# A change to a kernel

A Trainium2 kernel in raw Bass. Each change is traced through the code before it is run; then its result is given, and at the end why.

## The inputs

From the reference program:

~~~python
D_MODEL = 1024
BATCH = 1
SEQ = 256
DEPTH = 2
GRID_W = 64
CTX_LEN = 256
EPS = 1e-6
FOURIER_HEADS = 4
FOURIER_HEAD_DIM = D_MODEL // 8
FOURIER_WIDTH = FOURIER_HEADS * FOURIER_HEAD_DIM
HEAD_DIM = 64
N_Q_HEADS = (D_MODEL // 2) // HEAD_DIM
N_KV_HEADS = 2
GQA_GROUP = N_Q_HEADS // N_KV_HEADS
ATTN_WIDTH = N_Q_HEADS * HEAD_DIM
KV_WIDTH = N_KV_HEADS * HEAD_DIM
Q_END = FOURIER_WIDTH + ATTN_WIDTH
IN_WIDTH = Q_END + 2 * KV_WIDTH
MIX_WIDTH = FOURIER_WIDTH + ATTN_WIDTH
WINDOW = 128
BLOCK = 128
ROPE_THETA = 10000.0
POOL_WINDOWS = (2, 4, 8, 16)
POOL_GROUP = D_MODEL // len(POOL_WINDOWS)
FFN_HIDDEN = ((-(-8 * D_MODEL // 3)) + 255) // 256 * 256
N_EVEN = (DEPTH + 1) // 2
N_ODD = DEPTH // 2
DEPTH_2 = 1
DN_HEADS = 8
DN_HEAD_DIM = 128
DN_W = DN_HEADS * DN_HEAD_DIM
DN_CONV = 4
DN_CHUNK = 64
NSA_HEADS = 16
NSA_GROUPS = 4
NSA_REP = NSA_HEADS // NSA_GROUPS
NSA_HEAD_DIM = 64
NSA_W = NSA_HEADS * NSA_HEAD_DIM
NSA_KV_W = NSA_GROUPS * NSA_HEAD_DIM
NEG = -1e30
def setup_inputs(seed=0):
    out = dict(first_inputs(seed))
    for name, value in second_inputs(seed + 1).items():
        if name != "x":
            out[name + "_2"] = value
    return out
def setup_inputs(seed=0):
    import zlib
    import numpy as np
    out = dict(_drawn_inputs(seed))
    spreads = {}
    factors = {'ctx': 2.927,
     'norm_mix_g': 3.026,
     'attn_sink': 64.0,
     'norm_mix_2': 4.391,
     'dn_out_norm_2': 8.0,
     'nsa_q_norm_2': 8.0,
     'nsa_k_norm_cmp_2': 200.0,
     'nsa_k_norm_slc_2': 92.262,
     'nsa_k_norm_win_2': 34.4,
     'cmp_pos_k_2': 8.0,
     'cmp_pos_v_2': 29.736,
     'norm_mlp_2': 12.586}
    for name, (base, spread) in spreads.items():
        noise = np.random.default_rng([zlib.crc32(name.encode()), seed]).standard_normal(out[name].shape)
        drawn = base * np.exp(spread * noise) if base else spread * noise
        out[name] = __import__('jax').numpy.asarray(drawn.astype(out[name].dtype))
    for name, factor in factors.items():
        out[name] = (out[name] * factor).astype(out[name].dtype)
    return out
~~~

## The kernel

This version passes the check below. Parts that the changes do not touch are left out, as marked.

~~~python
from contextlib import ExitStack
import numpy as np
import concourse.bass as bass
from concourse import mybir
F32 = mybir.dt.float32
F32R = mybir.dt.float32r
ALU = mybir.AluOpType
ACT = mybir.ActivationFunctionType
AX = mybir.AxisListType.X
D = 1024
T = 256
KT = 8
EPS = 1e-6
# ... lines 14 to 27 left out
    def add(name, n, size=SLOT, split=True, first=0):
# ... lines 29 to 96 left out
class Mark:
# ... lines 98 to 101 left out
    def up(self, *steps):
        self.n += 1
        for s in steps:
            assert self.value.setdefault(s, self.n) == self.n, s
        return self.sem, 1
    def note(self, step):
        assert self.value.setdefault(step, self.n) == self.n, step
    def now(self):
        return self.sem, self.n
    def at(self, *step):
        step = step[0] if len(step) == 1 else step
        return self.sem, self.value[step] if self.counted else 0
# ... lines 114 to 116 left out
    def wait_ge(self, sem, value):
        if self.seen.get(id(sem), 0) < value:
            self.seen[id(sem)] = value
            self.eng.wait_ge(sem, value)
# ... lines 121 to 129 left out
    def take(self, *until):
        i = self.n % self.count
        self.n += 1
        before, self.until[i] = self.until[i], until
        return i, before
# ... lines 135 to 175 left out
    def take(self, name, ahead=AHEAD):
        n = self.unit
        c, o, size = UNITS[n]
        assert PLAN[c][0] == name, (name, PLAN[c])
        if o == 0:
            assert c == self.chunk, (name, c, self.chunk)
            self.chunk += 1
        self.unit += 1
        new = self.split_to(n)
        for k in range(n + 1, min(n + ahead + 1, len(UNITS))):
            if k >= self.split:
                if self.uheld[k % NUNIT] or not self.may_load(UNITS[k][0]):
                    break
                new += self.split_to(k)
        self.fetch()
        return n, new
# ... lines 192 to 199 left out
    slot_of, earlier = [], []
# ... lines 201 to 209 left out
LOADS = [SLOT_OF[:c + 1].count(s) for c, s in enumerate(SLOT_OF)]
UNITS = [(c, o, min(UNIT, size - o)) for c, (_, _, size, split) in enumerate(PLAN) if split
# ... lines 212 to 214 left out
for _n, (_c, _o, _size) in enumerate(UNITS):
    FIRST_UNIT.setdefault(_c, _n)
    LAST_UNIT[_c] = _n
PAIRS0 = [(j, t) for j in range(4) for t in range(2)]
N0 = len(PAIRS0)
# ... lines 220 to 225 stand in the diff
def region(c):
    return sum(c >= EXTRA[k][0] for k in (1, 2))
def program(nc, a):
    ctx = ExitStack()
    with ctx:
        area = [ctx]
        def sb(name, shape, dt=F32):
            return area[-1].enter_context(nc.sbuf_tensor("sb_" + name, shape, dt))
# ... lines 234 to 239 left out
        bank = [ctx.enter_context(nc.psum_tensor(f"bank{i}", [128, 512], F32)) for i in range(8)]
        RG, RO, RA = (0, 1, 2), (3, 7), (4, 5, 6)
        RGS, RAS = (0, 1), (2, 4, 5, 6)
# ... lines 243 to 255 left out
        sq = sb("sq", [128, KT, T])
# ... lines 257 to 264 left out
        more = [None, None, None]
# ... lines 266 to 269 left out
        more[0] = sb("more0", [128, 2, SLOT])
# ... lines 271 to 293 left out
        more[1] = sb("more", [128, NEXTRA, SLOT])
# ... lines 295 to 299 left out
        vtm = sb("vtm", [128, 8, 2, 128])
        qk = sb("qk", [128, 16, T])
# ... lines 302 to 304 left out
        beta = sb("beta", [128, 2, 8])
        gg = sb("gg", [128, 2, 8])
        ea = sb("ea", [128, 8])
        gate = sb("gate", [128, 2, 48])
# ... lines 309 to 319 stand in the diff
        ptc = sb("ptc", [128, 4, 2, 128])
        csts = sb("cst", [128, 2, 3, 16])
        scope()
# ... lines 323 to 348 left out
        more[2] = sb("more2", [128, NEXTRA, SLOT])
# ... lines 350 to 358 left out
        def flat(ap):
            return ap.rearrange("p a t -> p (a t)")
# ... lines 361 to 370 left out
        def lo_done(n):
            return lo_dve.at(n)
        ones, ident, blk = K("ones"), K("ident"), K("blk")
# ... lines 374 to 380 stand in the diff
        Mq = flat(R1[:, 0:12, :]).rearrange("p (h c) -> p h c", h=8)
        Wc = flat(R1[:, 12:16, :]).rearrange("p (h c) -> p h c", h=8)
        Wb = flat(R1[:, 16:24, :]).rearrange("p (n c) -> p n c", n=16)
        XY = flat(qk[:, 0:8, :]).rearrange("p (n z c i) -> p n z c i", n=4, z=2, c=4)
        Ys = flat(qk[:, 8:16, :]).rearrange("p (n c) -> p n c", n=16)
        Wl = flat(sq[:, 0:4, :]).rearrange("p (n c) -> p n c", n=16)
        us = qk[:, 0:8, :].rearrange("p h (t d) -> p h t d", t=2)
        sq3 = R1[:, 16:22, :].rearrange("p (n e) t -> p n (e t)", n=3)
# ... lines 389 to 395 left out
        def ps_of(step):
            return bank[bank_of.get(step, 0)]
# ... lines 398 to 401 left out
        def tensor_program(te):
            P, F = Waiter(te), Flow()
            turn, until_of = {}, {}
            def take(of, step, *until):
                b = of[turn.get(of, 0) % len(of)]
                turn[of] = turn.get(of, 0) + 1
                for mark, s in until_of.get(b, ()):
                    P.wait_ge(*mark.at(s))
                until_of[b] = until
                bank_of[step] = b
                return bank[b]
# ... lines 413 to 425 left out
            def mean_square(norm, k):
                if k == 0:
                    take(RA, ("ms", norm), (dve, ("var", norm)))
                P.wait_ge(*act.at("sq", norm, k))
# ... lines 430 to 696 left out
            def cmp_scores(t):
                for u in range(2):
                    ps = take(RA, ("cs", t, u), (dve, ("cs", t, u)))
                    for aa in range(2):
                        for r in range(4):
                            n = aa * 4 + r
                            P.wait_ge(*dve.at("nq", n))
# ... lines 704 to 713 left out
            def ns_scores(i):
# ... lines 715 to 717 left out
                P.wait_ge(*dve.at("nq", n))
                P.wait_ge(*dve.at("nq", 8 + 2 * e + aa))
# ... lines 720 to 753 left out
            def values2(e):
                two = [take(RG, ("vsw", e, t), (act, ("vsw", e, t))) for t in range(2)]
                for k in range(KT):
# ... lines 757 to 761 left out
                    for t in range(2):
                        q = slice(t * 128, (t + 1) * 128)
# ... lines 764 to 792 left out
            def attn_tail(i):
                if 0 <= i - 2 < N2:
                    ns_turn(i - 2)
# ... lines 796 to 823 stand in the diff
            f2_later(25)
            pe.note("f2")
            def fill_z(j):
                u, _ = F.take("f3")
# ... lines 828 to 843 left out
            def decay(hd):
                ps = take(RA, ("decay", hd), (act, ("decay", hd)))
                P.wait_ge(*dve.at("rg", hd))
                r = rg[:, hd % 2, :]
                te.matmul(ps[:, 0:T], K("mgt"), r[:, 0:T], start=True, stop=False, skip_group_check=True)
                te.matmul(ps[:, 128:T], ones, r[:, T:384], start=False, stop=True, skip_group_check=True)
# ... lines 850 to 856 stand in the diff
                ps = take(RG, ("kkp", hd), (dve, ("W", hd)))
                te.matmul(ps[:, 0:T], kT_[:, 0:128], kT_, start=True, stop=True)
                te.matmul(ps[:, T:384], kT_[:, 128:T], kT_[:, 128:T], start=True, stop=True).then_inc(*pe.up(("kkp", hd)))
# ... lines 860 to 866 left out
            def level_first(n):
                P.wait_ge(*pool.at("mask", 0, n))
                ps = take(RA, ("first", n), (dve, ("X", 0, n)))
                for c in range(4):
                    for p in HALVES:
                        end = te.matmul(ps[p, c * 64:(c + 1) * 64], Wl[p, 4 * n + c, :], ident[p, p], start=True, stop=True)
                end.then_inc(*pe.up(("first", n)))
            def level_up(lv, n):
                ps = take(RA, ("lup", lv, n), (act, ("M", lv, n)))
                P.wait_ge(*dve.at("X", lv - 1, n))
                if lv < 6:
                    P.wait_ge(*pool.at("mask", lv, n))
                    for c in range(4):
                        for p in HALVES:
# ... lines 881 to 912 left out
            for t in range(2):
                for g in range(2):
                    ps = take(RA, ("u", t, g), (dve, ("u", t, g)))
                    for c in range(4):
# ... lines 917 to 919 left out
                        P.wait_ge(*act.at("vt", 16 + hd))
                        if t:
                            P.wait_ge(*dve.at("v2", g))
                        end = te.matmul(ps[:, c * 128:(c + 1) * 128], Ys[:, 2 * hd + t, :], vtm[:, hd, t, :], start=True, stop=True)
                    end.then_inc(*pe.up(("u", t, g)))
                fill()
                if t == 0:
                    for g in range(2):
                        ps = take(RA, ("wu", g), (dve, ("v2", g)))
# ... lines 929 to 934 left out
            for p2 in range(4):
                ps = take(RG, ("od", p2), (dve, ("od", p2)))
                for e in range(2):
                    hd = 2 * p2 + e
                    P.wait_ge(*dve.at("u", 1, hd // 4))
                    P.wait_ge(*dve.at("Mq", hd))
                    te.matmul(ps[:, e * T:(e + 1) * T], us[:, hd, 0, :], Mq[:, hd, 0:T], start=True, stop=False, skip_group_check=True)
# ... lines 942 to 949 stand in the diff
                gated("gd", j, odh, odl, "od_", RG)
            pe.note(("x", "mix2"))
            for j in range(8):
# ... lines 953 to 965 left out
            for j in range(8):
                ps = take(RG, ("mdown", j), (dve, ("out", j)))
                for k in range(NH2):
# ... lines 969 to 973 left out
                    c = slice((n % 8) * 128, (n % 8 + 1) * 128)
# ... lines 975 to 980 left out
        def scalar_program(sc):
# ... lines 982 to 989 left out
            def split(units):
                for n in units:
# ... lines 992 to 995 left out
                    sc.activation(hi, x, ACT.Copy).then_inc(*hi_done.up(n))
# ... lines 997 to 1000 left out
            def square(norm, k, src, landed_, free):
                if k == 0:
                    A.wait_ge(s_con0, 16)
                    sc.activation(warm[:, :], ones[:, 0:1], ACT.Sqrt).then_inc(*act.up())
# ... lines 1005 to 1007 left out
                sc.activation(sq[:, k, :], src[:, k, :], ACT.Square).then_inc(*act.up(("sq", norm, k)))
            def deviation(norm, r):
                A.wait_ge(*dve.at("var", norm))
                sc.activation(r[:, :], r[:, :], ACT.Sqrt).then_inc(*act.up(("sd", norm)))
            def upper(norm, shift, hi, free=None):
                if free:
                    A.wait_ge(*pe.at(free))
                for k in range(KT):
# ... lines 1016 to 1019 left out
                    else:
                        sc.activation(hi[:, k, :], r, ACT.Copy).then_inc(*act.up(("xh", norm, k)))
# ... lines 1022 to 1035 left out
            for e in range(2):
                A.wait_ge(*pe.at("ada0", 3))
                sc.activation(fTrow[:, e * 512:(e + 1) * 512], ps_of(("row", e))[0:2, :], ACT.Copy).then_inc(*act.up(("row", e)))
# ... lines 1039 to 1044 left out
            def turned_raw(n):
                A.wait_ge(*pe.at("q", n))
                sc.activation(temp(("qraw", n), (dve, ("rotated", n)), (dve, ("q", n))), ps_of(("q", n))[:, 0:T], ACT.Copy).then_inc(*act.up(("qraw", n)))
# ... lines 1048 to 1053 left out
            for j in range(4):
                weights("mixin")
                A.wait_ge(*pe.at("f", j))
                sc.activation(fT[:, j, :], ps_of(("f", j))[:, 0:T], ACT.Copy).then_inc(*act.up(("f", j)))
# ... lines 1058 to 1062 left out
            sc.activation(kT[:, 1, :], ps_of("kc")[:, 0:T], ACT.Copy).then_inc(*act.up("kc"))
            weights("mixin")
            for e in range(2):
                for t in range(2):
                    A.wait_ge(*pe.at("v", e, t))
                    sc.activation(v0[:, e, t, :], ps_of(("v", e, t))[:, 0:128], ACT.Copy).then_inc(*act.up(("v", e, t)))
            c_dft = F.raw("dft")
            for i in range(N0 + 3):
                if i < N0:
                    j, t = PAIRS0[i]
                    A.wait_ge(*dve.at("nmax", i))
                    for u in range(2):
                        hd, n = j + 4 * u, 2 * i + u
                        pr = SBs[:, i % 4, u, :]
                        sc.activation(pr, pr, ACT.Exp, bias=st[:, 16 + n:17 + n], accum_out=st[:, 32 + n:33 + n]).then_inc(*act.up())
                        sc.activation(st[:, 48 + n:49 + n], C("sink", hd, hd + 1), ACT.Exp, bias=st[:, 16 + n:17 + n]).then_inc(*act.up(("e", i, u)))
                if 0 <= i - 1 < 4:
                    A.wait_ge(*pe.at("fo", i - 1))
                    sc.activation(ah[:, i - 1, :], ps_of(("fo", i - 1))[:, 0:T], ACT.Copy).then_inc(*act.up(("ah", i - 1)))
                    if i == 4:
                        F.used(c_dft)
                if i < 4:
                    for t in range(2):
                        A.wait_ge(*pe.at("g", i, t))
                        sc.activation(temp(("g", i, t), (pe, ("fo", i))), ps_of(("g", i, t))[:, 0:T], ACT.Copy).then_inc(*act.up(("g", i, t)))
                if 0 <= i - 2 < N0:
# ... lines 1089 to 1092 left out
                    for u in range(2):
                        A.wait_ge(*pe.at("pt", i - 2, u))
                        sc.activation(PTs[:, (i - 2) % 2, u, :], ps_of(("pt", i - 2, u))[:, :], ACT.Copy).then_inc(*act.up(("pt", i - 2, u)))
                if 0 <= i - 3 < N0:
                    j, t = PAIRS0[i - 3]
                    if t == 1:
                        A.wait_ge(*pe.at("pv", i - 3))
                        sc.activation(ah[:, 4 + j, :], ps_of(("o", j))[:, 0:T], ACT.Copy).then_inc(*act.up(("ah", 4 + j)))
# ... lines 1101 to 1106 left out
            def swiglu(layer, norm, after, free):
# ... lines 1108 to 1114 left out
                def store(j):
# ... lines 1116 to 1119 left out
                    sc.activation(hh[:, j, :], ta_of(("silu", layer, j)), ACT.Copy).then_inc(*act.up(("hh", layer, j)))
# ... lines 1121 to 1142 left out
            for g in range(4):
                if g % 2 == 0:
                    weights("poolw", 1)
                for t in range(2):
                    A.wait_ge(*pe.at("z", g, t))
                    sc.activation(z8[:, 2 * g + t, :], ps_of(("z", g, t))[:, 0:T], ACT.Copy).then_inc(*act.up(("z", g, t)))
# ... lines 1149 to 1164 left out
            sc.activation(beta[:, :, :], gt[:, :, 0:8], ACT.Tanh, scale=0.5).then_inc(*act.up("beta"))
            sc.activation(gate[:, :, :], gt[:, :, 16:64], ACT.Tanh, scale=0.5).then_inc(*act.up("gate"))
            A.wait_ge(*dve.at("dt"))
            sc.activation(gw[:, 0, :, :], gt[:, :, 8:16], ACT.Abs).then_inc(*act.up())
            A.wait_ge(*act.now())
            sc.activation(gw[:, 0, :, :], gw[:, 0, :, :], ACT.Exp, scale=-1.0).then_inc(*act.up("dtexp"))
            sc.activation(ea[:, :], C("alog"), ACT.Exp).then_inc(*act.up("ea"))
            A.wait_ge(*dve.at("dt1"))
# ... lines 1173 to 1179 stand in the diff
                if j == 6:
                    compressed2()
                if j < 12 and j % 2 == 0 and j > 0:
                    f1_deviation(j - 1)
                A.wait_ge(*pe.at("f1", j))
                ps = ps_of(("f1", j))[:, 0:T]
                if j >= 12:
                    sc.activation(kcv[:, j - 12, :], ps, ACT.Copy).then_inc(*act.up(("f1", j)))
# ... lines 1188 to 1192 left out
                sc.activation(sq[:, j % 4, :], ps, ACT.Square).then_inc(*act.up(("f1sq", j)))
                dst = nq[:, j, :] if j < 8 else ksw[:, j - 8, :]
                sc.activation(dst, ps, ACT.Copy).then_inc(*act.up(("f1", j)))
            def hidden(e):
# ... lines 1197 to 1201 left out
                sc.activation(hrow[:, :], ps_of(("hidden", e))[0:60, 0:128], ACT.Copy).then_inc(*act.up(("hidden", e)))
            def compressed(e):
                A.wait_ge(*dve.at("cubic", e))
                sc.activation(hx[:, 1, :], hx[:, 1, :], ACT.Tanh, scale=float(np.sqrt(2.0 / np.pi))).then_inc(*act.up(("gelu", e)))
            def compressed2():
# ... lines 1207 to 1209 left out
                sc.activation(hx[:, 0, :], hx[:, 2, :], ACT.Sqrt).then_inc(*act.up("kcsd"))
            def cmp_scores(t):
                A.wait_ge(*dve.at("cmax", t))
                pv = pcs[:, t, :, 0:15]
                sc.activation(pv, pv, ACT.Exp).then_inc(*act.up(("cexp", t)))
            def cmp_turn(t):
                A.wait_ge(*pe.at("ptc", t))
                sc.activation(ptc[:, :, t, :], ps_of(("ptc", t))[:, :].rearrange("p (g q) -> p g q", g=4), ACT.Copy).then_inc(*act.up(("ptc", t)))
            def attn_head(i):
                if i < N2:
# ... lines 1220 to 1222 left out
                    for u in range(2):
                        for t, (lo, hi) in enumerate(CUTS):
                            p = ss[:, i % 3, u, lo:hi]
                            sc.activation(p, p, ACT.Exp, bias=x[:, 1, u, t:t + 1], scale=slope((2 * aa + u) * 4 + r), accum_out=x[:, 2, u, t:t + 1]).then_inc(*act.up(("nsexp", i, u, t)))
            def attn_tail(i):
                if 0 <= i - 2 < N2:
                    if i - 2 >= 2:
                        A.wait_ge(*pe.at("npv", i - 4))
                    for u in range(2):
                        A.wait_ge(*pe.at("npt", i - 2, u))
                        sc.activation(pt2[:, i % 2, u, :], ps_of(("npt", i - 2, u))[:, 0:384], ACT.Copy).then_inc(*act.up(("npt", i - 2, u)))
                if 0 <= i - 3 < N2:
                    aa, r, e = PAIRS2[i - 3]
                    j = aa * 4 + r
                    if e == 1:
                        A.wait_ge(*pe.at("npv", i - 3))
                        sc.activation(onh[:, j, :], ps_of(("no", j))[:, 0:T], ACT.Copy).then_inc(*act.up(("onh", j)))
            def values2(e):
# ... lines 1241 to 1243 left out
                for t in range(2):
                    sc.activation(vsw[:, e, t, :], ps_of(("vsw", e, t))[:, 0:T], ACT.Copy).then_inc(*act.up(("vsw", e, t)))
# ... lines 1246 to 1264 left out
            A.wait_ge(*pool.at("f1"))
            for e in range(2):
                attn_head(e)
# ... lines 1268 to 1301 stand in the diff
            f2_later(24)
            f2_later(25)
            act.note("f2")
            A.wait_ge(*pe.at("f2"))
            A.wait_ge(*dve.at("f2"))
            A.wait_ge(*pool.at("f2"))
            def gated(name, j):
# ... lines 1309 to 1311 left out
                sc.activation(temp((name, j), (dve, (name, j)) if name == "gn" else (dve, ("mx", j))),
                              ps_of((name, j))[:, 0:T], ACT.Tanh, scale=0.5).then_inc(*act.up((name, j)))
            fillers = iter(range(16))
            def fill(n=1):
                for _ in range(n):
# ... lines 1317 to 1322 left out
                    sc.activation(temp(("zz", j), (dve, ("zz", j))), ps_of(("zz", j))[:, 0:T], ACT.Tanh, scale=0.5).then_inc(*act.up(("zz", j)))
            def decay(hd):
# ... lines 1325 to 1327 left out
                sc.activation(Ebuf[:, hd % 2, :], ps_of(("decay", hd))[:, 0:384], ACT.Exp).then_inc(*act.up(("decay", hd)))
# ... lines 1329 to 1336 left out
            for i, (lv, n) in enumerate(LEVELS):
# ... lines 1338 to 1342 left out
                if lv < 6:
                    sc.activation(Msb[:, n, 0:T], ps_of(("lup", lv, n))[:, 0:T], ACT.Copy).then_inc(*act.up(("M", lv, n)))
                else:
                    sc.activation(Msb[64:128, n, 0:T], ps_of(("lup", lv, n))[64:128, 0:T], ACT.Copy, scale=-1.0).then_inc(*act.up(("M", lv, n)))
            fill(3)
            for p2 in range(4):
                A.wait_ge(*pe.at("od", p2))
# ... lines 1350 to 1352 left out
                if p2 == 3:
                    A.wait_ge(*pe.at("odss", 0))
                sc.activation(sq3[:, p2 % 3, :], ps_of(("od", p2))[:, :], ACT.Square).then_inc(*act.up(("odsq", p2)))
            fill()
            A.wait_ge(*dve.at("odvar", 3))
            sc.activation(flat(var3), flat(var3), ACT.Sqrt).then_inc(*act.up("odsd"))
# ... lines 1359 to 1361 left out
            for j in range(8):
# ... lines 1363 to 1366 left out
                sc.activation(odh[:, j, :], z8b[:, j, :], ACT.Copy).then_inc(*act.up(("odh", j)))
            def mixed(j):
                A.wait_ge(*dve.at("mix", j))
                sc.activation(mxh[:, j, :], ta_of(("gd", j)), ACT.Copy).then_inc(*act.up(("mxh", j)))
# ... lines 1371 to 1382 left out
            def store(j):
# ... lines 1384 to 1387 left out
                sc.activation(hh2[:, j, :], ta_of(("relu", j)), ACT.Copy).then_inc(*act.up(("mhh", j)))
# ... lines 1389 to 1401 left out
        def vector_program(ve):
# ... lines 1403 to 1419 left out
            def inverse_deviation(norm, r):
                V.wait_ge(*pe.at("ms", norm))
                ve.tensor_scalar(r[:, :], ps_of(("ms", norm))[:, 0:T], 1.0 / D, EPS, ALU.mult, ALU.add).then_inc(*dve.up(("var", norm)))
                V.wait_ge(*act.at("sd", norm))
                ve.reciprocal(r[:, :], r[:, :]).then_inc(*dve.up(("rs", norm)))
            def apply(norm, src, r, scale, shift, hi, lo):
                V.wait_ge(*dve.at("rs", norm))
                V.wait_ge(*dve.now())
                for k in range(KT + 1):
                    if k < KT:
                        ve.scalar_tensor_tensor(temp((norm, k), (norm, k)), src[:, k, :], scale[:, k:k + 1], r[:, :], ALU.mult, ALU.mult).then_inc(*dve.up(("r", norm, k)))
# ... lines 1431 to 1448 left out
            def scaled(i, gain, scale):
                ve.scalar_tensor_tensor(scl[:, i, :], scale, 1.0, gain, ALU.add, ALU.mult).then_inc(*dve.up())
# ... lines 1451 to 1484 left out
            def turned(n):
# ... lines 1486 to 1492 left out
                V.wait_ge(*dve.now())
# ... lines 1494 to 1509 left out
            def head0(i):
# ... lines 1511 to 1518 left out
                V.wait_ge(*dve.now())
                ve.scalar_tensor_tensor(st[:, 16 + 2 * i:18 + 2 * i], st[:, 2 * i:2 * i + 2], -1.0, nsink[:, j:8:4], ALU.mult, ALU.min).then_inc(*dve.up(("nmax", i)))
            def weigh0(i):
# ... lines 1522 to 1524 left out
                V.wait_ge(*dve.now())
                ve.reciprocal(total, total).then_inc(*dve.up())
                V.wait_ge(*dve.now())
# ... lines 1528 to 1576 left out
                    ve.tensor_tensor(r, r, ps_of(("up", layer, j))[:, T:2 * T], ALU.mult).then_inc(*dve.up(("prod", layer, j)))
# ... lines 1578 to 1596 left out
            V.wait_ge(*dve.now())
            scaled(3, C("nm", 8, 16), mods[:, 1, 8:16])
            ve.tensor_tensor(gcol[:, :], mods[:, 1, 16:24], C("ps"), ALU.mult).then_inc(*dve.up("gcol"))
# ... lines 1600 to 1623 left out
            V.wait_ge(*act.at("beta"))
            ve.tensor_scalar(beta[:, :, :], beta[:, :, :], 1.0, 0.5, ALU.add, ALU.mult).then_inc(*dve.up("beta"))
# ... lines 1626 to 1635 left out
            V.wait_ge(*dve.now())
            ve.tensor_tensor(gg[:, :, :], gg[:, :, :], gw[:, 1, :, :], ALU.add).then_inc(*dve.up())
            V.wait_ge(*act.at("ea"))
            V.wait_ge(*dve.now())
            for t in range(2):
                ve.scalar_tensor_tensor(gg[:, t, :], gg[:, t, :], -1.0, ea[:, :], ALU.mult, ALU.mult).then_inc(*dve.up(("gg", t)))
# ... lines 1642 to 1654 stand in the diff
                for i in (j - 1, j):
# ... lines 1656 to 1662 stand in the diff
                    unit_rms(j - 2)
                if j == 6:
                    compressed_keys()
                if j == 10:
# ... lines 1667 to 1669 left out
            def blocks(e):
# ... lines 1671 to 1675 left out
                for u in range(2):
                    p = slice(64 * u, 64 * u + 64)
# ... lines 1678 to 1683 left out
            def compressed(e):
# ... lines 1685 to 1688 left out
                V.wait_ge(*dve.now())
                ve.tensor_tensor(hx[:, 1, :], hx[:, 0, :], hx[:, 0, :], ALU.mult).then_inc(*dve.up())
                V.wait_ge(*dve.now())
                ve.tensor_scalar(hx[:, 1, :], hx[:, 1, :], 0.044715, 1.0, ALU.mult, ALU.add).then_inc(*dve.up())
                V.wait_ge(*dve.now())
# ... lines 1694 to 1696 left out
                V.wait_ge(*dve.now())
                ve.tensor_scalar(hx[:, 1, :], hx[:, 1, :], 0.5, None, ALU.mult).then_inc(*dve.up(("gelu", e)))
            def compressed_keys():
                v, r, w = hx[:, 2, :], hx[:, 0, :], hx[:, 1, :]
                V.wait_ge(*pe.at("kcsq"))
                ve.tensor_scalar(v, ps_of("kcsq")[:, 0:60], 1.0 / 64, EPS, ALU.mult, ALU.add).then_inc(*dve.up("kcvar"))
                V.wait_ge(*act.at("kcsd"))
                ve.reciprocal(r, r).then_inc(*dve.up())
                V.wait_ge(*dve.now())
                ve.tensor_tensor(w, r, r, ALU.mult).then_inc(*dve.up())
                V.wait_ge(*dve.now())
                ve.scalar_tensor_tensor(w, w, -0.5, v, ALU.mult, ALU.mult).then_inc(*dve.up())
                V.wait_ge(*dve.now())
                ve.scalar_tensor_tensor(r, w, 1.5, r, ALU.add, ALU.mult).then_inc(*dve.up())
                V.wait_ge(*dve.now())
                ve.scalar_tensor_tensor(flat(kcn[:, :, :]), ps_of("kcmp")[:, 0:60], C("knc"), r, ALU.mult, ALU.mult).then_inc(*dve.up("kcn"))
# ... lines 1713 to 1717 left out
            def compressed_values2():
                V.wait_ge(*pe.at("vcmp"))
                ve.tensor_copy(flat(vcx[:, :, :]), ps_of("vcmp")[:, 0:T]).then_inc(*dve.up("vcx"))
            def cmp_scores(t):
# ... lines 1722 to 1730 left out
                V.wait_ge(*dve.now())
                ve.tensor_reduce(cst[:, 0, :], pv, AX, ALU.max).then_inc(*dve.up())
                V.wait_ge(*dve.now())
                ve.tensor_tensor(pv, pv, cst[:, 0, :].unsqueeze(2).to_broadcast([128, 16, 15]), ALU.subtract).then_inc(*dve.up())
                V.wait_ge(*dve.now())
                ve.tensor_tensor(pv, pv, K("slope").unsqueeze(2).to_broadcast([128, 16, 15]), ALU.mult).then_inc(*dve.up(("cmax", t)))
            def cmp_weigh(t):
# ... lines 1738 to 1741 left out
                V.wait_ge(*dve.now())
                ve.reciprocal(cst[:, 1, :], cst[:, 1, :]).then_inc(*dve.up())
                V.wait_ge(*dve.now())
# ... lines 1745 to 1747 left out
                if t == 0:
                    V.wait_ge(*dve.now())
                    ve.tensor_scalar(cst[:, 2, :], cst[:, 2, :], K("valid"), None, ALU.mult).then_inc(*dve.up())
                V.wait_ge(*dve.now())
                ve.tensor_tensor(pv, pv, cst[:, 2, :].unsqueeze(2).to_broadcast([128, 16, 15]), ALU.mult).then_inc(*dve.up(("pc", t)))
            def ns_scores(i):
# ... lines 1754 to 1762 left out
                V.wait_ge(*dve.now())
                n = i // 2
                ve.tensor_tensor(x[:, 1, :, :], x[:, 0, :, :], K("nslope", 2 * n, 2 * n + 2).unsqueeze(2).to_broadcast([128, 2, 2]), ALU.mult).then_inc(*dve.up(("nsneg", i)))
            def ns_weigh(i):
# ... lines 1767 to 1769 left out
                ve.reciprocal(x[:, 3, :, :], x[:, 2, :, :]).then_inc(*dve.up())
                V.wait_ge(*dve.now())
                ve.tensor_tensor(x[:, 3, :, :], x[:, 3, :, :], gatev[:, :, :, aa, r, 1 + e].rearrange("p t u -> p u t"), ALU.mult).then_inc(*dve.up())
                V.wait_ge(*dve.now())
# ... lines 1774 to 1818 left out
            V.wait_ge(*pool.at("f1"))
            for e in range(2):
                attn_head(e)
# ... lines 1822 to 1844 stand in the diff
            def convolve(j):
                dst = qk[:, j, :] if j < 16 else sq[:, j % 8, :]
                ps = ps_of(("f2", j))
# ... lines 1848 to 1866 stand in the diff
            f2_later(25)
            dve.note("f2")
            V.wait_ge(*pe.at("f2"))
            V.wait_ge(*act.at("f2"))
            V.wait_ge(*pool.at("f2"))
# ... lines 1872 to 1889 left out
                ve.tensor_scalar(rg[:, m, 0:T], K("ule"), gg[:, 0, hd:hd + 1], None, ALU.mult).then_inc(*dve.up())
                ve.tensor_scalar(rg[:, m, T:384], K("ule", 0, 128), gg[:, 1, hd:hd + 1], None, ALU.mult).then_inc(*dve.up(("rg", hd)))
            def products(hd):
# ... lines 1893 to 1903 stand in the diff
                        ve.scalar_tensor_tensor(Wb[p, 2 * hd + t, 0:128 - 64 * b], ps[p, s], beta[p, t, hd:hd + 1], Ebuf[p, m, s],
                                                ALU.mult, ALU.mult).then_inc(*dve.up(*[("W", hd)] * (t * b)))
            sources(0)
# ... lines 1907 to 1920 left out
            for lv, n in LEVELS:
# ... lines 1922 to 1927 left out
                elif lv == 5:
                    ve.tensor_tensor(two[0:64, 0:T], two[0:64, 0:T], ps[0:64, 0:T], ALU.subtract).then_inc(*dve.up(("X", lv, n)))
                    for p in HALVES:
                        ve.tensor_tensor(Ys[p, 4 * n:4 * n + 4, p], XY[p, n, 1, :, :], ps[p, T:2 * T].rearrange("p (c i) -> p c i", c=4),
                                         ALU.subtract).then_inc(*dve.up(*[("Y", lv, n)] * (p is HALVES[1])))
                else:
                    ve.tensor_copy(Ys[0:64, 4 * n:4 * n + 4, 64:128], ps[0:64, 0:T].rearrange("p (c i) -> p c i", c=4)).then_inc(*dve.up(("Y", lv, n)))
            for t in range(2):
                for g in range(2):
                    hs = slice(4 * g, 4 * g + 4)
                    V.wait_ge(*pe.at("u", t, g))
                    ve.tensor_tensor(us[:, hs, t, :], heads4(ps_of(("u", t, g))), beta[:, t, hs].unsqueeze(2).to_broadcast([128, 4, 128]),
                                     ALU.mult).then_inc(*dve.up(("u", t, g)))
                fill()
                if t == 0:
                    for g in range(2):
                        hs = slice(4 * g, 4 * g + 4)
                        V.wait_ge(*pe.at("wu", g))
                        ve.tensor_tensor(vtm[:, hs, 1, :], vtm[:, hs, 1, :], heads4(ps_of(("wu", g))), ALU.subtract).then_inc(*dve.up(("v2", g)))
                    fill()
            for p2 in range(4):
                two = flat(z8b[:, 2 * p2:2 * p2 + 2, :])
                V.wait_ge(*pe.at("od", p2))
                V.wait_ge(*act.at("odsq", p2))
# ... lines 1952 to 1958 stand in the diff
                v2, o2 = flat(var3[:, 2 * p2:2 * p2 + 2, :]), flat(z8b[:, 2 * p2:2 * p2 + 2, :])
                V.wait_ge(*act.at("odsd"))
                ve.reciprocal(v2, v2).then_inc(*dve.up(("od1", p2)))
                fill((1, 1, 2, 2)[p2])
                V.wait_ge(*dve.at("ongain"))
                V.wait_ge(*dve.at("od1", p2))
                ve.scalar_tensor_tensor(o2, o2, ongain[:, :], v2, ALU.mult, ALU.mult).then_inc(*dve.up(("on2", p2)))
# ... lines 1966 to 1976 left out
            for j in range(8):
# ... lines 1978 to 1982 left out
                V.wait_ge(*dve.now())
# ... lines 1984 to 2013 left out
        def gpsimd_program(gp):
# ... lines 2015 to 2026 left out
            def decay(hd):
                G.wait_ge(*act.at("decay", hd))
                gp.tensor_tensor(Ebuf[:, hd % 2, :], Ebuf[:, hd % 2, :], K("mge"), ALU.mult).then_inc(*pool.up(("E", hd)))
# ... lines 2030 to 2048 left out
            G.wait_ge(*pool.now())
# ... lines 2050 to 2108 left out
def pack(w, order=None):
    k, n = w.shape
    t = w.reshape(k // 128, 128, n // 128, 128).transpose(2, 0, 1, 3)
    return chunked(t if order is None else t[order])
# ... lines 2113 to 2165 left out
    end = np.arange(15) * 16 + 31
# ... lines 2167 to 2186 left out
    sc = 1.0 / np.sqrt(256.0 * 128)
    cn, sn = np.cos(a2) * sc, -np.sin(a2) * sc
    return np.concatenate([np.cos(a1), np.sin(a1), cn[:128], cn[128:], sn[:128], sn[128:]], 1).astype(np.float32)
def pool_tables():
    out = np.zeros((4, 128, 2, 256), np.float32)
    t = np.arange(256)
    for g, w in enumerate((2, 4, 8, 16)):
# ... lines 2194 to 2197 left out
def layout(i):
# ... lines 2199 to 2206 left out
    r["mixin"] = pack(np.concatenate([w[:, :512], w[:, 512:1024][:, perm], w[:, 1024:]], 1), [4, 5, 6, 7, 0, 1, 2, 3, 8, 9])
    w = f["mix_out_w"][0]
    r["mixout"] = pack(np.concatenate([w[:512], w[512:][perm]], 0))
    for l in range(2):
        r[f"w13_{l}"] = turns([f["ffn_w1"][l], f["ffn_w3"][l]])
        r[f"w2_{l}"] = pack(f["ffn_w2"][l])
    r["poolw"] = np.stack([kmajor(f["pool_w"][0, g]) for g in range(4)], 1).reshape(1, 128, 2048)
    r["poolm"] = pool_tables().transpose(1, 0, 2, 3).reshape(1, 128, 2048)
    r["dft"] = dft_table()[None]
    w = f["w_in_2"][0]
    perm2 = np.concatenate([np.arange(64) + 64 * ((2 * aa + u) * 4 + rr) for aa in range(2) for rr in range(4) for u in range(2)])
# ... lines 2218 to 2224 stand in the diff
    r["gd"] = turns([cut(6720, 1024), f["w_proj_dn_2"][0]])
    r["gn"] = turns([cut(7744, 1024), f["w_proj_nsa_2"][0][perm2]])
    r["wout2"] = pack(f["w_out_2"][0])
    r["up"], r["down"] = pack(f["w_up_2"][0]), pack(f["w_down_2"][0])
# ... lines 2229 to 2237 left out
    two = lambda v: np.concatenate([v, v], 0)
# ... lines 2239 to 2248 left out
    put("conv", f["dn_conv_2"][0].reshape(4, 24, 128).transpose(2, 1, 0).reshape(128, 96))
# ... lines 2250 to 2278 left out
~~~

## The check

Each version is built for the chip and then run in the instruction-level simulator with its race detector on. The run must end, and the outputs must be finite and agree with the reference within bounds. A version can fail by a data race, a semaphore race, a deadlock, NaN or inf, wrong values, a read of memory that it has not written, or a refusal by the build. The simulator fills memory that was never written with NaN and refuses most reads of bytes that still belong to an earlier tile.

## Change 1, to the kernel above

~~~diff
--- before.py
+++ after.py
@@ -220,6 +220,7 @@
 PAIRS2 = [(aa, r, e) for aa in range(2) for r in range(4) for e in range(2)]
 N2 = len(PAIRS2)
 STEPS2 = [(j + 1) * (N2 + 1) // 24 - j * (N2 + 1) // 24 for j in range(24)]
+F2 = (*range(8, 16), *range(8), *range(16, 24))
 CUTS = ((0, 128), (128, 384))
 HALVES = (slice(0, 64), slice(64, 128))
 LEVELS = [(lv, n) for lv in range(1, 7) for n in range(4)]
@@ -309,11 +310,14 @@
         gw = sb("gw", [128, 2, 2, 8])
         qg = sb("qg", [128, 8])
         ongain = sb("ongain", [128, 1])
+        ksum = sb("ksum", [128, 2, 8])
+        kroot = sb("kroot", [128, 2, 8])
+        qrow = sb("qrow", [128, 2, T])
         scope()
         nq = sb("nq", [128, 8, T])
         ksw = sb("ksw", [128, 4, T])
         vsw = sb("vsw", [128, 2, 2, T])
-        nv = sb("nv", [128, 2, 4, T])
+        nv = sb("nv", [128, 4, T])
         kcn = sb("kcn", [128, 2, 30])
         vcx = sb("vcx", [128, 4, 64])
         pcs = sb("pc", [128, 2, 16, 32])
@@ -374,7 +378,6 @@
         id64 = K("id64").unsqueeze(1).to_broadcast([128, 4, 64])
         gatev = gate[:, :, :].rearrange("p t (a u r b) -> p t u a r b", a=2, u=2, r=4)
         fTrow = flat(fT[0:2, :, :])
-        v8 = nv[:, :, :, :].rearrange("p a b t -> p (a b) t")
         erg = Msb[:, :, :].rearrange("p n c -> p (n c)")[:, 0:1536].rearrange("p (n c) -> p n c", n=4)
         var3 = Msb[:, :, :].rearrange("p n (a t) -> p (n a) t", a=2)
         Ebuf, rg = erg[:, 0:2, :], erg[:, 2:4, :]
@@ -796,28 +799,38 @@
                 if 0 <= i - 3 < N2:
                     ns_values(i - 3)
             def f2_later(s):
-                j = s - 2
-                if 0 <= j < 16 and j % 2:
+                if not 0 <= s - 2 < 24:
+                    return
+                j = F2[s - 2]
+                if 8 <= j < 16 and j % 2:
                     ps = take(RAS, ("qks", j), (dve, ("qkv", j)))
                     for e in range(2):
                         P.wait_ge(*act.at("qksq", j - 1 + e))
-                        end = te.matmul(ps[:, e * T:(e + 1) * T], ones, sq[:, j % 8 - 1 + e, :], start=True, stop=True)
+                        for t in range(2):
+                            c = 2 * t + e
+                            end = te.matmul(ps[:, c:c + 1], sq[:, j % 8 - 1 + e, t * 128:(t + 1) * 128], ones[:, 0:1], start=True, stop=True)
                     end.then_inc(*pe.up(("qks", j)))
-                if 16 <= j < 24:
+                if j in (3, 7):
+                    ps = take(RAS, ("qrow", j // 4), (act, ("qrow", j // 4)))
+                    for g in range(4):
+                        P.wait_ge(*act.at("qksq", j - 3 + g))
+                        end = te.matmul(ps[32 * g:32 * g + 32, 0:T], ones[:, 0:32], sq[:, j - 3 + g, :], start=True, stop=True)
+                    end.then_inc(*pe.up(("qrow", j // 4)))
+                if j >= 16:
                     P.wait_ge(*dve.at("conv", j))
                     ps = take(RAS, ("vt", j), (act, ("vt", j)))
                     for t in range(2):
                         end = te.transpose(ps[:, t * 128:(t + 1) * 128], sq[:, j % 8, t * 128:(t + 1) * 128], ident)
                     end.then_inc(*pe.up(("vt", j)))
             step = 2
-            for j in range(24):
-                if STEPS2[j]:
+            for s, j in enumerate(F2):
+                if STEPS2[s]:
                     attn_head(step)
                 u, _ = F.take("f2")
                 ps = take(RGS, ("f2", j), (dve, ("f2", j)))
                 product(u, xh, xl, "mix2", ps[:, 0:T]).then_inc(*pe.up(("f2", j), ("unit", u)))
-                f2_later(j)
-                if STEPS2[j]:
+                f2_later(s)
+                if STEPS2[s]:
                     attn_tail(step)
                     step += 1
             f2_later(24)
@@ -850,7 +863,7 @@
                 te.matmul(ps[:, T:384], K("mgt"), r[:, T:384], start=True, stop=True, skip_group_check=True).then_inc(*pe.up(("decay", hd)))
             def products(hd):
                 kT_, qT_ = qk[:, 8 + hd, :], qk[:, hd, :]
-                P.wait_ge(*dve.at("len", 15, 3))
+                P.wait_ge(*dve.at("conv", 7))
                 ps = take(RG, ("qkp", hd), (dve, ("Mq", hd)))
                 te.matmul(ps[:, 0:T], kT_[:, 0:128], qT_, start=True, stop=True)
                 te.matmul(ps[:, T:384], kT_[:, 128:T], qT_[:, 128:T], start=True, stop=True).then_inc(*pe.up(("qkp", hd)))
@@ -942,8 +955,14 @@
                     end = te.matmul(ps[:, e * T + 128:(e + 1) * T], us[:, hd, 1, :], Mq[:, hd, T:384], start=False, stop=True, skip_group_check=True)
                 end.then_inc(*pe.up(("od", p2)))
                 ps = take(RA, ("odss", p2), (dve, ("odvar", p2)))
-                P.wait_ge(*act.at("odsq", p2))
-                te.matmul(ps[:, :], ones, sq3[:, p2 % 3, :], start=True, stop=True).then_inc(*pe.up(("odss", p2)))
+                for e in range(2):
+                    hd = 2 * p2 + e
+                    p, c = slice(32 * (hd % 4), 32 * (hd % 4) + 32), slice(e * T, (e + 1) * T)
+                    P.wait_ge(*act.at("qrow", hd // 4))
+                    te.matmul(ps[:, c], ones[p, :], qrow[p, hd // 4, :], start=True, stop=False, skip_group_check=True)
+                    P.wait_ge(*act.at("odsq", p2))
+                    end = te.matmul(ps[:, c], ones, sq3[:, p2 % 3, c], start=False, stop=True, skip_group_check=True)
+                end.then_inc(*pe.up(("odss", p2)))
             pe.note("delta")
             fill(7)
             for j in range(8):
@@ -1173,7 +1192,7 @@
             sc.activation(gw[:, 1, :, :], gw[:, 1, :, :], ACT.Ln).then_inc(*act.up("dtln"))
             def f1_deviation(j):
                 A.wait_ge(*dve.at("hvar", j))
-                v2 = flat(nv[:, 0, (j % 4) - 1:(j % 4) + 1, :])
+                v2 = flat(nv[:, (j % 4) - 1:(j % 4) + 1, :])
                 sc.activation(v2, v2, ACT.Sqrt).then_inc(*act.up(("hsd", j)))
             def f1(j):
                 weights("f1")
@@ -1268,34 +1287,35 @@
                 values2(e)
                 cmp_turn(e)
             def f2_later(s):
-                for j0 in (7, 15):
-                    part = s - j0 - 3
-                    if 0 <= part < 4:
-                        v4 = flat(v8[:, 2 * part:2 * part + 2, :])
-                        sc.activation(v4, v4, ACT.Exp, scale=-0.5).then_inc(*act.up(("len", j0, part)))
-                j = s - 2
-                if j in (7, 15):
-                    A.wait_ge(*dve.at("qkv", j))
-                    sc.activation(flat(v8), flat(v8), ACT.Ln).then_inc(*act.up(("ln", j)))
-                    A.wait_ge(*act.now())
-                if 16 <= j < 24:
+                j = F2[s - 2] if 0 <= s - 2 < 24 else -1
+                if j in (3, 7):
+                    A.wait_ge(*pe.at("qrow", j // 4))
+                    sc.activation(qrow[:, j // 4, :], ps_of(("qrow", j // 4))[:, 0:T], ACT.Copy, scale=128 * 128 * EPS / 32).then_inc(*act.up(("qrow", j // 4)))
+                if j >= 16:
                     A.wait_ge(*pe.at("vt", j))
-                    sc.activation(vtm[:, j - 16, :, :].rearrange("p t d -> p (t d)"), ps_of(("vt", j))[:, 0:T], ACT.Copy, scale=0.5).then_inc(*act.up(("vt", j)))
-                j = s - 1
-                if 0 <= j < 24:
+                    if j == 16:
+                        A.wait_ge(*act.at("kroot"))
+                    for t in range(2):
+                        sc.activation(vtm[:, j - 16, t, :], ps_of(("vt", j))[:, t * 128:(t + 1) * 128], ACT.Copy,
+                                      scale=kroot[:, t, j - 16:j - 15]).then_inc(*act.up(*[("vt", j)] * t))
+                if s == 11:
+                    A.wait_ge(*dve.at("qkv", 15))
+                    sc.activation(kroot[:, :, :], ksum[:, :, :], ACT.Sqrt, scale=0.25).then_inc(*act.up("kroot"))
+                if 0 <= s - 1 < 24:
+                    j = F2[s - 1]
                     src = qk[:, j, :] if j < 16 else sq[:, j % 8, :]
                     A.wait_ge(*dve.at("f2", j))
                     sc.activation(temp(("f2", j), (dve, ("conv", j))), src, ACT.Tanh, scale=0.5).then_inc(*act.up(("f2", j)))
                     if j < 16:
                         A.wait_ge(*dve.at("conv", j))
-                        if j >= 8:
-                            A.wait_ge(*pe.at("qks", (j - 8) // 2 * 2 + 1))
+                        if j < 8:
+                            A.wait_ge(*pe.at("qks", j // 2 * 2 + 9))
                         sc.activation(sq[:, j % 8, :], src, ACT.Square).then_inc(*act.up(("qksq", j)))
             step = 2
-            for j in range(24):
+            for s in range(24):
                 weights("f2")
-                f2_later(j)
-                if STEPS2[j]:
+                f2_later(s)
+                if STEPS2[s]:
                     attn_head(step)
                     attn_tail(step)
                     step += 1
@@ -1642,13 +1662,13 @@
             V.wait_ge(s_con2, 16)
             ve.tensor_scalar(qg[:, :], K("invs"), C("qn"), None, ALU.mult).then_inc(*dve.up("qg"))
             def f1_variance(j):
-                v2 = flat(nv[:, 0, (j % 4) - 1:(j % 4) + 1, :])
+                v2 = flat(nv[:, (j % 4) - 1:(j % 4) + 1, :])
                 V.wait_ge(*pe.at("hs", j))
                 if j > 1:
                     V.wait_ge(*dve.at("nq", j - 2))
                 ve.tensor_scalar(v2, ps_of(("hs", j))[:, :], 1.0 / 64, EPS, ALU.mult, ALU.add).then_inc(*dve.up(("hvar", j)))
             def unit_rms(j):
-                v2 = flat(nv[:, 0, (j % 4) - 1:(j % 4) + 1, :])
+                v2 = flat(nv[:, (j % 4) - 1:(j % 4) + 1, :])
                 V.wait_ge(*act.at("hsd", j))
                 ve.reciprocal(v2, v2).then_inc(*dve.up())
                 V.wait_ge(*dve.now())
@@ -1656,7 +1676,7 @@
                     d = nq[:, i, :] if i < 8 else ksw[:, i - 8, :]
                     gain = qg[:, i:i + 1] if i < 8 else C("kns") if i < 10 else C("knw")
                     V.wait_ge(*act.at("f1", i))
-                    ve.scalar_tensor_tensor(d, d, gain, nv[:, 0, i % 4, :], ALU.mult, ALU.mult).then_inc(*dve.up(("nq", i)))
+                    ve.scalar_tensor_tensor(d, d, gain, nv[:, i % 4, :], ALU.mult, ALU.mult).then_inc(*dve.up(("nq", i)))
             def f1(j):
                 weights("f1")
                 if j < 12 and j % 2 and j > 1:
@@ -1822,23 +1842,18 @@
                 weights("tm1")
                 weights("tm1")
             def f2_later(s):
-                for j0 in (7, 15):
-                    part = s - j0 - 3
-                    if 0 <= part < 4:
-                        o = 2 * part
-                        v4, q4 = flat(v8[:, o:o + 2, :]), flat(qk[:, j0 - 7 + o:j0 - 5 + o, :])
-                        V.wait_ge(*act.at("len", j0, part))
-                        V.wait_ge(*dve.at("conv", j0))
-                        ve.tensor_tensor(q4, q4, v4, ALU.mult).then_inc(*dve.up(("len", j0, part)))
-                j = s - 2
-                if 0 <= j < 16 and j % 2:
-                    m = j % 8
+                j = F2[s - 2] if 0 <= s - 2 < 24 else -1
+                if 8 <= j < 16 and j % 2:
                     V.wait_ge(*pe.at("qks", j))
-                    if j > 8:
-                        V.wait_ge(*dve.at("len", 7, m // 2))
-                    ve.tensor_scalar(flat(v8[:, m - 1:m + 1, :]), ps_of(("qks", j))[:, :], 4 * EPS, None, ALU.add).then_inc(*dve.up(("qkv", j)))
-                j = s - 1
-                if 0 <= j < 24:
+                    ve.tensor_scalar(ksum[:, :, j - 9:j - 7], ps_of(("qks", j))[:, 0:4].rearrange("p (t e) -> p t e", t=2), 4 * EPS, None, ALU.add).then_inc(*dve.up(("qkv", j)))
+                if s == 12:
+                    V.wait_ge(*act.at("kroot"))
+                    ve.reciprocal(ksum[:, :, :], ksum[:, :, :]).then_inc(*dve.up())
+                    V.wait_ge(*dve.now())
+                    V.wait_ge(*dve.at("beta"))
+                    ve.tensor_tensor(beta[:, :, :], beta[:, :, :], ksum[:, :, :], ALU.mult).then_inc(*dve.up("kbeta"))
+                if 0 <= s - 1 < 24:
+                    j = F2[s - 1]
                     dst = qk[:, j, :] if j < 16 else sq[:, j % 8, :]
                     V.wait_ge(*act.at("f2", j))
                     ve.scalar_tensor_tensor(dst, ta_of(("f2", j)), 1.0, dst, ALU.add, ALU.mult).then_inc(*dve.up(("conv", j)))
@@ -1848,19 +1863,19 @@
                 wcol = C("conv", 4 * j, 4 * j + 4)
                 V.wait_ge(*pe.at("f2", j))
                 if j >= 16:
-                    V.wait_ge(*pe.at("qks", (j - 8) // 2 * 2 + 1))
+                    V.wait_ge(*pe.at("qrow", (j - 16) // 4))
                 ve.tensor_scalar(dst, ps[:, 0:T], wcol[:, 3:4], None, ALU.mult).then_inc(*dve.up())
                 for d in range(1, 4):
                     V.wait_ge(*dve.now())
                     ve.scalar_tensor_tensor(dst[:, d:T], ps[:, 0:T - d], wcol[:, 3 - d:4 - d], dst[:, d:T], ALU.mult, ALU.add).then_inc(*dve.up(*[("f2", j)] * (d == 3)))
             step = 2
-            for j in range(24):
-                if STEPS2[j]:
+            for s, j in enumerate(F2):
+                if STEPS2[s]:
                     attn_head(step)
                 weights("f2")
-                f2_later(j)
+                f2_later(s)
                 convolve(j)
-                if STEPS2[j]:
+                if STEPS2[s]:
                     attn_tail(step)
                     step += 1
             f2_later(24)
@@ -1893,11 +1908,11 @@
                 m = hd % 2
                 V.wait_ge(*pool.at("E", hd))
                 V.wait_ge(*pe.at("qkp", hd))
-                ve.scalar_tensor_tensor(Mq[:, hd, :], ps_of(("qkp", hd))[:, 0:384], float(128 ** -0.5), Ebuf[:, m, :], ALU.mult, ALU.mult).then_inc(*dve.up(("Mq", hd)))
+                ve.tensor_tensor(Mq[:, hd, :], ps_of(("qkp", hd))[:, 0:384], Ebuf[:, m, :], ALU.mult).then_inc(*dve.up(("Mq", hd)))
                 ps = ps_of(("kkp", hd))
                 V.wait_ge(*pe.at("kkp", hd))
                 ve.tensor_tensor(Wc[:, hd, :], ps[:, 128:T], Ebuf[:, m, 128:T], ALU.mult).then_inc(*dve.up())
-                V.wait_ge(*dve.at("beta"))
+                V.wait_ge(*dve.at("kbeta"))
                 for t in range(2):
                     for b, p in enumerate(HALVES):
                         s = slice((0, T)[t] + 64 * b, (0, T)[t] + 128)
@@ -1952,7 +1967,7 @@
                 V.wait_ge(*dve.at("zz", 2 * p2 + 1))
                 ve.tensor_tensor(two, ps_of(("od", p2))[:, :], two, ALU.mult).then_inc(*dve.up(("od", p2)))
                 V.wait_ge(*pe.at("odss", p2))
-                ve.tensor_scalar(flat(var3[:, 2 * p2:2 * p2 + 2, :]), ps_of(("odss", p2))[:, :], 1.0 / 128, EPS, ALU.mult, ALU.add).then_inc(*dve.up(("odvar", p2)))
+                ve.tensor_scalar(flat(var3[:, 2 * p2:2 * p2 + 2, :]), ps_of(("odss", p2))[:, :], 1.0 / 128, 128 * EPS * 4 * EPS, ALU.mult, ALU.add).then_inc(*dve.up(("odvar", p2)))
             fill()
             ve.tensor_scalar(ongain[:, :], C("on"), 0.5, None, ALU.mult).then_inc(*dve.up("ongain"))
             for p2 in range(4):
@@ -2218,7 +2233,7 @@
     cut = lambda s, n: w[:, s:s + n]
     r["f1"] = pack(np.concatenate([cut(4112, 1024)[:, perm2], cut(5648, 256), cut(6160, 256), cut(5136, 256), cut(5392, 256)], 1),
                    [12, 13, 14, 15, *range(12)])
-    r["f2"] = pack(cut(0, 3072))
+    r["f2"] = pack(cut(0, 3072), [*range(8, 16), *range(8), *range(16, 24)])
     r["f3"] = pack(cut(3072, 1024))
     r["tm0"] = kmajor(np.concatenate([cut(4096, 16), cut(6672, 48)], 1)).reshape(1, 128, 512)
     r["tm1"] = np.stack([kmajor(cut(5904, 256)), kmajor(cut(6416, 256))]).reshape(2, 128, 2048)
~~~

### Trace

1. The hunks, in order.
- `F2` gives a visiting order: k heads 8..15, q heads 0..7, v 16..23.
- New buffers `ksum`, `kroot` (64 bytes a partition each) and `qrow` (2048); `nv` loses 4096 bytes; `v8` goes.
- PE `f2_later`: one-column `qks`, new `qrow` matmuls, index by `F2`; the PE loop runs over `F2`.
- PE `products` waits on `("conv", 7)`; `odss` becomes four matmuls.
- ACT: `nv` index; Ln/Exp removed; `qrow` copy, `kroot`, per-token scale on `vtm`; changed `sq` guard.
- DVE: `nv` index; `ksum`, `kbeta`; normalising multiplies removed; changed `sq` guard; loop; `Mq` without its factor; `kbeta` wait; `odvar` constant.
- Host: `f2` packed in the new order.

2. Does the weight order match? `pack(cut(0, 3072), [*range(8, 16), *range(8), *range(16, 24)])` makes unit s of `f2` equal to tile `F2[s]`. PE takes units sequentially and files each under `("f2", j)` with j = `F2[s]`. `wcol = C("conv", 4 * j, 4 * j + 4)` is indexed by true j. Trip s=0 handles 8, s=8 handles 0, s=16 handles 16, s=23 handles 23. The match holds.

3. Is the k algebra right? With n² = sum of k² + 4 EPS, dividing u by n gives u' = (beta/n²)(n·v − Σ k·k decay u'). The code multiplies `beta` by the reciprocal of `ksum`. It scales v by `kroot` = sqrt(0.25 n²) = n/2, the half replacing the old `scale=0.5`. `Wb` uses `beta` after `kbeta`, `Wc` carries raw k·k, and `us` multiplies by the new `beta`. The output uses u'·(k·q). All consistent; the scaling is a diagonal similarity, so the inverse is the same one rescaled.

4. The q algebra. The true output is o'·128^-0.5/nq, so the RMS denominator becomes mean(o'²) + 128·EPS·(sum q² + 4 EPS). `qrow` holds 128·128·EPS/32 times sum q² on 32 partitions; `ones[p, :]` adds the 32 copies to 128·128·EPS·sum q²; `odvar` divides by 128. The constant `128 * EPS * 4 * EPS` supplies the rest. `odsq` squares the raw `("od", p2)` bank, so both terms use the same o'. Correct.

5. Layout of `ksum`. `sq[:, slot, t*128:(t+1)*128]` as stationary with `ones[:, 0:1]` gives one sum per token on partitions, column c = 2t+e. The DVE view `"p (t e) -> p t e"` goes to `ksum[:, :, j-9:j-7]`: j=9 gives heads 0,1; j=15 gives 6,7. `vtm[:, j - 16, t, :]` has tokens on partitions and uses `kroot[:, t, j-16:j-15]`: head 0 for j=16, head 7 for j=23. `beta` is `[128, 2, 8]`, the same order.

6. Layout of `qrow`. At j=3, g=0..3 reads slots 0..3 and writes partitions 32g; at j=7, slots 4..7. The reader takes quadrant `hd % 4` and half `hd // 4`. All 128 partitions of `ps[:, 0:T]` are written before ACT reads.

7. Are these operands legal? Output starts are 0/32/64/96 with 32 stationary columns; `ones[p, :]` and `qrow[p, ...]` start at the same partition, also 0..96. The Trainium skill's TensorE page gives those four as tile positions. A `[128, 1]` scale pointer is an ACTIVATE operand.

8. Written bits. The four `qrow` writes lie in different quadrants, and the skill's PSUM page says `start=True` clears only the quadrants written. In `odss`, e=0 writes `c` with start, then adds; e=1's start clears bits over the bank, but columns 0:256 are already complete and only bits are cleared. In `qks`, each column is a finished product. Could row tiles collide in the `odss` bank? The order is the row tile of head 0, a full K=128 matmul, the row tile of head 1, a full matmul; a matmul spanning all row groups lies between the two small ones. Closed by that order.

9. Reuse of `sq`. k squares at s=1..8 fill slots 0..7. For q, `pe.at("qks", j // 2 * 2 + 9)`: j=0,1 wait on 9, j=2 on 11, j=7 on 15, each the reader of that slot. v convolution waits on `("qrow", (j - 16) // 4)`: 16..19 on group 0, 20..23 on group 1. PE waited on every `qksq` in the group, so the ACT write is ordered too.

10. Timing of the small ops. PE `qks` 15 issues at s=9, needing `qksq` 15 from ACT at s=8. DVE `qkv` 15 is at s=9. ACT makes `kroot` at s=11 after waiting on it. DVE waits on `kroot` at s=12 before overwriting `ksum`; `V.wait_ge(*dve.now())` separates reciprocal from multiply. ACT's first `vt` is s=18, with `act.at("kroot")` waited. `qrow` 0 is at s=13 and 1 at s=17; DVE needs them at s=16 and s=20. No backward dependency.

11. Could a bank wait close a cycle? `f2_later` takes from `RAS`; for a cycle ACT must wait in `f2_later(s)` on PE while PE waits for ACT's later `attn_tail` of the same trip. PE's tail is issued after its `f2_later`, so its takes cannot precede it. Score banks of this trip's head are consumed by DVE, whose `attn_head` precedes its `f2_later`. Other occupants are from earlier trips. The score and turn bodies are partly left out, but the printed order shows no cycle.

12. Tail trips. `f2_later(24)` covers `F2[23]` and `F2[22]`; `f2_later(25)` covers `F2[23]` on the s-2 side. PE returns early for s<2; j=-1 matches no branch on ACT and DVE. `[("vt", j)] * t` names the mark only on the second copy, which is the last reader of the bank.

13. Removed marks. `("len", ...)` was waited on in `products` and the removed blocks. `("conv", 7)` is after `("conv", 15)` in DVE order, so it covers all q and k. Other readers of `len` or of `nv`'s second half would stand in left-out lines; none is printed.

14. Space. In the `nv` area the total falls by 4096−2176 bytes. In the area holding `R1` it grows by 2176 bytes; that total cannot be formed from the printed lines. `qrow` is declared before `scope()` beside `ongain`, which is also used late, so it lives until `odss`.

15. Forecast: nothing printed fails. The riskiest new access is v's overwrite of `sq` while `qrow` reads it, closed by `V.wait_ge(*pe.at("qrow", (j - 16) // 4))`. What remains is unseen space and the partition-96 matmul operands. The version is expected to pass.

Verdict before the run: it passes the check (chance of passing: 80 in 100).

### Result

The version failed with a data race.

~~~text
PsumBankConflict: PSUM bank conflict (core 0): PE WRITE(bank6) and the earlier PE WRITE(bank6) both use PSUM bank 6, partitions 0-31, and nothing orders them: the earlier instruction is PE instruction #6390 and engine PE is only synchronized with PE instructions through #6389. PSUM collision: two Tensor Engine matmuls from different row tiles (stationary operands at SBUF partitions 0 and 32, tiling mode 32x128) write the same PSUM bank quadrant (partitions 0-127 and 0-127) without ordering. The PE array runs different row tiles of one tiling mode concurrently; on trn2 this is NRT error 1004 (PSUM_COLLISION) at 4 or more fp32 columns per matmul and silently wrong sums at 1-2 columns.
Prior Instruction I-7562 :  PE Matmult out=[dt.float32@bank6_set:[[512, 128], [1, 256]]] in=[dt.float32@sb_qrow_set:[[512, 32], [1, 256]], dt.float32@sb_con0_set:[[384, 32], [1, 128]]] start_tensor_calc=True stop_tensor_calc=False tile_size=(32, 128) tile_position=(0, 0) 
Current Instruction I-7565 :  PE Matmult out=[dt.float32@bank6_set+256:[[512, 128], [1, 256]]] in=[dt.float32@sb_qrow_set+16384:[[512, 32], [1, 256]], dt.float32@sb_con0_set+12288:[[384, 32], [1, 128]]] start_tensor_calc=True stop_tensor_calc=False tile_size=(32, 128) tile_position=(32, 0) 
~~~

## Trying a fix

The message names two TensorE writes to bank6, both starting at PSUM partition 0. Prior I-7562 reads `qrow` from partition 0 and writes columns 0:256 with row tile (0, 0). Current I-7565 reads from partition 32 and writes columns 256:512 with row tile (32, 0). These are the `odss` matmuls on `ones[p, :]` for e=0 and e=1 at p2=0. PE is synchronized only through #6389, so nothing waits for #6390. The new loop increments once, after e=1; the full-height matmul between the two is no wait, and the race detector did not count it as ordering the row tiles. A repair must wait for completion of the e=0 matmuls before the e=1 row tile. The same pair recurs at each p2, with tiles 64 and 96 at odd p2, and one loop edit covers all. The `qrow` writers use all 128 rows and separate output quadrants. A wait needs no further bank or mask.

~~~diff
--- before.py
+++ after.py
@@ -960,8 +960,10 @@
                     p, c = slice(32 * (hd % 4), 32 * (hd % 4) + 32), slice(e * T, (e + 1) * T)
                     P.wait_ge(*act.at("qrow", hd // 4))
+                    if e:
+                        P.wait_ge(*pe.now())
                     te.matmul(ps[:, c], ones[p, :], qrow[p, hd // 4, :], start=True, stop=False, skip_group_check=True)
                     P.wait_ge(*act.at("odsq", p2))
                     end = te.matmul(ps[:, c], ones, sq3[:, p2 % 3, c], start=False, stop=True, skip_group_check=True)
-                end.then_inc(*pe.up(("odss", p2)))
+                    end.then_inc(*pe.up(*[("odss", p2)] * e))
             pe.note("delta")
             fill(7)
~~~

The e=0 full matmul now increments `pe`, and e=1 waits for that count, so the earlier row tile has completed before the next one writes the bank. The name `("odss", p2)` still marks only the last matmul. Four unnamed increments shift later counts consistently, and the awaited matmul precedes the wait, so no cycle arises. No space is added. What remains is a fault in the later delta output or its numerics that the first stop hid. Chance of passing: 86 in 100.

The patched version passed the check.

The run confirms that waiting for the e=0 matmuls clears the report at every `p2`, and no second fault showed; the patched version was not run on a chip. The patch cures the fault with an explicit completion wait. It adds one wait at each `p2`, four in all. The try said that a repair must wait for the e=0 matmuls; that is more than the rule asks, since a wait on the e=0 row tile alone, or a separate bank for each row tile, would also keep the two writes apart. No part of the change is lost, and no other printed place needs the same mend.

## Why change 1 failed

The deciding rule is in the Trainium skill's PSUM page: two TensorE writes from different row tiles of one tiling mode may not touch one bank quadrant unordered, and software has to keep them apart. Before the change, each `odss` bank took one matmul over all 128 rows, so it had no row tiles. Whether the full-array matmul between the two row tiles would keep them apart on a chip was not run, so chip harm stays unclear.

The trace in hindsight. Step 8 went wrong. It raised the exact question, "Could row tiles collide in the `odss` bank?", and closed it with "a matmul spanning all row groups lies between the two small ones". That took issue order for completion. The printed lines already showed the condition: `hd % 4` differs between e=0 and e=1, both outputs are `ps[:, c]` of one `take(RA, ("odss", p2), ...)`, and the waits printed between them are on ACT's marks, not on the earlier matmul. Step 7 cited the legal tile positions without the bank limit that comes with them. Step 15 then said wrongly that "nothing printed fails", named v's overwrite of `sq` as the riskiest access and left only "unseen space and the partition-96 matmul operands" as doubts, although partitions 0 and 32 already meet the condition. The patched version keeps both row tiles and puts a wait on PE's own mark between them.

To carry over. When a change adds matmuls that use different row tiles of one tiling mode, check that no two of them write one PSUM bank quadrant unless a wait or an explicit drain makes sure that the earlier one has completed. Disjoint columns are no ordering, and the race detector did not count a full-array matmul between them as ordering either.
